# A change to a kernel

A Trainium2 kernel in raw Bass. Each change is traced through the code before it is run; then its result is given, and at the end why.

## The inputs

From the reference program:

~~~python
D_MODEL = 1024
BATCH = 1
SEQ = 1024
DEPTH = 2
DEC_BATCH = 1
DEC_SEQ = 256
PAST_LEN = 128
N_MIXERS = 2
N_CONV_LAYERS = (DEPTH + 1) // 2
N_ATTN_LAYERS = DEPTH // 2
CONV_WIDTH = 31
N_HEADS = 16
HEAD_DIM = D_MODEL // N_HEADS
N_KV_HEADS = 4
GROUP = N_HEADS // N_KV_HEADS
WINDOW = 128
BLOCK = 128
D_FF = 2752
FFN_CONV_WIDTH = 3
LN_EPS = 1e-5
NEG_BIG = -1e30
DEEPNORM_ALPHA = (2.0 * DEPTH) ** 0.25
DEEPNORM_BETA = (8.0 * DEPTH) ** -0.25
kernel_name = "hybrid_conformer_swa_convffn_encoder"
_drawn_inputs = setup_inputs
def setup_inputs(seed: int = 0) -> dict:
    key = jax.random.key(seed)
    ks = jax.random.split(key, 32)
    D, F, KVD = D_MODEL, D_FF, N_KV_HEADS * HEAD_DIM
    nA, nB = N_CONV_LAYERS, N_ATTN_LAYERS
    def nrm(k, shape, scale):
        return jax.random.normal(k, shape, jnp.float32) * scale
    def gain(k, shape):
        return 1.0 + nrm(k, shape, 0.02)
    beta = DEEPNORM_BETA
    w_k = nrm(ks[10], (nB, D, KVD), D ** -0.5)
    w_v = nrm(ks[11], (nB, D, KVD), D ** -0.5 * beta)
    return {
        "x_prompt": nrm(ks[0], (BATCH, SEQ, D), 1.0),
        "x_sample": nrm(ks[1], (DEC_BATCH, DEC_SEQ, D), 1.0),
        "conv_w_pw1": nrm(ks[2], (nA, D, 2 * D), D ** -0.5),
        "conv_b_pw1": nrm(ks[3], (nA, 2 * D), 0.02),
        "conv_w_dw": nrm(ks[4], (nA, CONV_WIDTH, D), CONV_WIDTH ** -0.5),
        "conv_b_dw": nrm(ks[5], (nA, D), 0.02),
        "conv_norm_g": gain(ks[6], (nA, D)),
        "conv_norm_b": nrm(ks[7], (nA, D), 0.02),
        "conv_w_pw2": nrm(ks[8], (nA, D, D), D ** -0.5 * beta),
        "conv_b_pw2": nrm(ks[9], (nA, D), 0.02),
        "attn_w_q": nrm(ks[12], (nB, D, N_HEADS * HEAD_DIM), D ** -0.5),
        "attn_w_kv": jnp.concatenate([w_k, w_v], axis=-1),
        "attn_w_o": nrm(ks[13], (nB, N_HEADS * HEAD_DIM, D), D ** -0.5 * beta),
        "attn_sink": nrm(ks[14], (nB, N_HEADS), 0.5),
        "ffn_w_up": nrm(ks[15], (DEPTH, D, 2 * F), D ** -0.5),
        "ffn_w_dw": nrm(ks[16], (DEPTH, FFN_CONV_WIDTH, 2 * F), FFN_CONV_WIDTH ** -0.5),
        "ffn_b_dw": nrm(ks[17], (DEPTH, 2 * F), 0.02),
        "ffn_w_down": nrm(ks[18], (DEPTH, F, D), F ** -0.5 * beta),
        "ln_mix_g": gain(ks[19], (DEPTH, D)),
        "ln_mix_b": nrm(ks[20], (DEPTH, D), 0.02),
        "ln_ffn_g": gain(ks[21], (DEPTH, D)),
        "ln_ffn_b": nrm(ks[22], (DEPTH, D), 0.02),
    }
def setup_inputs(seed=0):
    import zlib
    import numpy as np
    out = dict(_drawn_inputs(seed))
    spreads = {}
    factors = {'conv_b_pw1': 8.0,
     'conv_b_dw': 6.591,
     'conv_norm_g': 22.647,
     'conv_norm_b': 24.206,
     'conv_b_pw2': 21.607,
     'attn_sink': 8.0,
     'ffn_b_dw': 6.666}
    for name, (base, spread) in spreads.items():
        noise = np.random.default_rng([zlib.crc32(name.encode()), seed]).standard_normal(out[name].shape)
        drawn = base * np.exp(spread * noise) if base else spread * noise
        out[name] = __import__('jax').numpy.asarray(drawn.astype(out[name].dtype))
    for name, factor in factors.items():
        out[name] = (out[name] * factor).astype(out[name].dtype)
    return out
~~~

## The kernel

This version passes the check below. Parts that the changes do not touch are left out, as marked.

~~~python
from contextlib import ExitStack
import concourse.bass as bass
from concourse import mybir
F32 = mybir.dt.float32
F32R = mybir.dt.float32r
I32 = mybir.dt.int32
ALU = mybir.AluOpType
ACT = mybir.ActivationFunctionType
AX_X = mybir.AxisListType.X
P = 128
HALF = 512
RAW = 4
RING = 8
class Count:
# ... lines 15 to 18 left out
    def one(self):
        self.n += 1
        return 1
    def now(self):
        return self.loop + self.n
    def rounds(self, engine, count, body):
        before = self.n
# ... lines 26 to 32 left out
def trunk(nc, w, out_prompt, out_sample, residual_dram):
    D = w["x_prompt"].shape[2]
    S0, S1 = w["x_prompt"].shape[1], w["x_sample"].shape[1]
    T = S0 + S1
    TT = T // P
    KT = D // P
    T0 = S0 // P
    TAPS = w["conv_w_dw"].shape[1]
    PAD = TAPS // 2
    NKV = 4
    NH = w["attn_sink"].shape[1]
    GROUP = NH // NKV
    HD = D // NH
    KVD = NKV * HD
    F = w["ffn_w_down"].shape[1]
    FT = F // P
    FR = F - FT * P
    DEPTH = w["ffn_w_up"].shape[0]
    ALPHA = (2.0 * DEPTH) ** 0.25
    EPS = 1e-5
    SLOPES = [2.0 ** (-8.0 * (h + 1) / NH) for h in range(NH)]
# ... lines 54 to 56 left out
    GROUPS = (FT - 1) // 2
    assert 2 * GROUPS + 1 == FT and GROUPS % 2 == 0
    CONV_COLS = 2 * FT + 1
    UNIT = 2
# ... lines 61 to 64 left out
    B_KV = B_FFN0 + N_FFN
    B_Q = B_KV + 8
    B_O = B_Q + KT * UNIT
    B_FFN1 = B_O + 2 * KT
    N_PIECES = B_FFN1 + N_FFN
    FFN_BASE = [B_FFN0, B_FFN1]
    with ExitStack() as ctx:
        def sb(name, shape, dt=F32, where=ctx):
            return where.enter_context(nc.sbuf_tensor(name, shape, dt))
        def sem(name):
            return ctx.enter_context(nc.semaphore(name))
# ... lines 76 to 78 left out
        raw = sb("raw_pieces", [P, RAW, HALF])
        WH = sb("w_hi", [P, RING, HALF], F32R)
        WL = sb("w_lo", [P, RING, HALF], F32R)
        ident = sb("ident", [P, P])
        ffn_tab = sb("ffn_conv_table", [P, DEPTH, 4, CONV_COLS])
# ... lines 84 to 91 left out
        sink = sb("sink_rows", [P, NH])
        with ExitStack() as a:
            glu = sb("glu", [P, PAD + S0 + PAD + S1 + PAD], where=a)
            acc = sb("conv_acc", [P, S0 + PAD + S1], where=a)
            sig = sb("sigmoid", [P, HALF], where=a)
            normed = sb("conv_normed", [P, 2, D], where=a)
            act_out = sb("conv_silu", [P, 2, KT, P], where=a)
        with ExitStack() as a:
            ffn_rows = sb("ffn_rows", [CONV_COLS, DEPTH, 4, P], where=a)
            conv_rows = sb("conv_rows", [TAPS, D], where=a)
            chan_rows = sb("chan_rows", [5 * KT, P], where=a)
            dist_i = sb("distance_int", [P, 3 * P], I32, where=a)
        with ExitStack() as a:
            gain = sb("gain_rows", [P, D], where=a)
            shift = sb("shift_rows", [P, D], where=a)
            HH = sb("h_hi", [P, 2, T], F32R, where=a)
            HL = sb("h_lo", [P, 2, T], F32R, where=a)
            gu_raw = sb("gate_up_raw", [P, 2, 1 + S0 + 1 + S1 + 1], where=a)
            g_conv = sb("gate_conv", [P, HALF + 1], where=a)
            u_conv = sb("up_conv", [P, HALF + 1], where=a)
        with ExitStack() as a:
            sb("gain_below", [P, D], where=a)
            sb("shift_below", [P, D], where=a)
            pw2_bias = sb("pw2_bias_rows", [P, D], where=a)
# ... lines 116 to 130 stand in the diff
        raw_landed = [sem(f"raw_landed{i}") for i in range(RAW)]
        piece_hi = sem("piece_hi")
        piece_split = sem("piece_split")
        piece_used = sem("piece_used")
        x_landed = [sem(f"x_landed{i}") for i in range(TT)]
        tables_landed = sem("tables_landed")
        consts_ready = sem("consts_ready")
        pool_step = sem("pool_step")
        pool_passed = sem("pool_passed")
        tab_turned = sem("tables_turned")
        tab_kept = sem("tables_kept")
        vec_step = sem("vec_step")
# ... lines 143 to 171 left out
        ffn_conv = sem("ffn_conv_done")
        ffn_gc = sem("ffn_gate_ready")
        ffn_silu = sem("ffn_silu_ready")
        ffn_h = sem("ffn_h_ready")
        down_done = sem("ffn_down_done")
        down_kept = sem("ffn_down_kept")
        qkv_done = sem("qkv_done")
        qkv_kept = sem("qkv_kept")
        score_done = sem("score_done")
# ... lines 181 to 187 stand in the diff
        av_hi = sem("av_hi")
        av_lo = sem("av_lo")
        block = ctx.enter_context(nc.Block())
        x_rows = [w["x_prompt"][0, t * P:(t + 1) * P, :] for t in range(T0)] + \
                 [w["x_sample"][0, t * P:(t + 1) * P, :] for t in range(TT - T0)]
        out_rows = [out_prompt[0, t * P:(t + 1) * P, :] for t in range(T0)] + \
                   [out_sample[0, t * P:(t + 1) * P, :] for t in range(TT - T0)]
        residual_rows = [residual_dram[t * P:(t + 1) * P, :] for t in range(TT)]
        def cols(t):
            return slice(t * P, (t + 1) * P)
        transfers = [1] * N_PIECES
        for p in [*range(B_Q, B_FFN1), *(b + 12 * GROUPS + 4 + h for b in FFN_BASE for h in range(2))]:
            transfers[p] = 2
        def landed(p):
            return 16 * sum(transfers[p % RAW:p + 1:RAW])
        @block.sync
        def _(sp):
# ... lines 205 to 207 left out
            def column_piece(p, mat, col, half, n=4, width=P, earlier=0):
                view = mat.rearrange("(k p) f -> p k f", p=P)
                slot_free(p, earlier)
                sp.dma_start(raw[:, p % RAW, :].rearrange("p (k f) -> p k f", f=width),
                             view[:, n * half:n * (half + 1), bass.ds(col, width)]
                             ).then_inc(raw_landed[p % RAW], 16)
            def paired_piece(p, view, half):
                slot_free(p)
                for s in range(2):
                    dst = raw[:, p % RAW, :].rearrange("p (k s f) -> p k s f", k=4, s=2)
                    sp.dma_start(dst[:, :, s, :], view[:, 4 * half:4 * half + 4, s, :]
# ... lines 219 to 233 left out
            for n in range(2):
                for k in range(KT):
                    row_piece(B_PW2 + n * KT + k, w["conv_w_pw2"][0, cols(k), n * HALF:(n + 1) * HALF])
            def ffn_pieces(layer):
                up, down, base = w["ffn_w_up"][layer], w["ffn_w_down"][layer], FFN_BASE[layer]
                with sp.Fori(0, GROUPS // 2) as i:
                    for g in range(2):
# ... lines 241 to 244 left out
                        for j in range(4):
                            row_piece(base + 12 * g + 8 + j,
                                      down[bass.ds(i * 4 * P + (2 * g + j % 2) * P, P),
                                           (j // 2) * HALF:(j // 2 + 1) * HALF], earlier=i * 24)
                p = base + 12 * GROUPS
                for j in range(4):
                    column_piece(p + j, up, (FT - 1) * P + (j // 2) * F, j % 2)
                rest = up.rearrange("(k p) (s f) -> p k s f", p=P, s=2)[:, :, :, FT * P:F]
                for half in range(2):
                    paired_piece(p + 4 + half, rest, half)
                for j in range(4):
                    n = j // 2
                    if j % 2 == 0:
                        row_piece(p + 6 + j, down[(FT - 1) * P:FT * P, n * HALF:(n + 1) * HALF])
                    else:
                        row_piece(p + 6 + j, down[FT * P:F, n * HALF:(n + 1) * HALF], height=FR)
# ... lines 261 to 265 left out
            q_cols = w["attn_w_q"][0].rearrange("(k p) (rr s r d) -> p k rr s r d", p=P, rr=2, s=2, r=GROUP)
            for c in range(KT):
                for half in range(2):
                    paired_piece(B_Q + 2 * c + half, q_cols[:, :, c // GROUP, :, c % GROUP, :], half)
            o_rows = w["attn_w_o"][0].rearrange("(rr s r d) n -> rr s r d n", rr=2, s=2, r=GROUP)
            for n in range(2):
                for k in range(KT):
                    p = B_O + n * KT + k
                    slot_free(p)
                    for s in range(2):
                        sp.dma_start(raw[s * HD:(s + 1) * HD, p % RAW, :],
# ... lines 277 to 282 stand in the diff
            pool.memset(ident[:], 0.0).then_inc(pool_step, step.one())
            pool.wait_ge(pool_step, step.now())
            pool.affine_select(out=ident[:], in_=ident[:], compare_op=ALU.not_equal, fill=1.0, base=0,
                               pattern=[[-1, P]], channel_multiplier=1).then_inc(consts_ready, 1)
            pool.memset(eps[:], EPS).then_inc(consts_ready, 1)
            def split(p, landed_value, used_value):
                pool.wait_ge(raw_landed[p % RAW], landed_value)
                if used_value is not None:
                    pool.wait_ge(piece_used, used_value)
                pool.sem_inc(pool_passed, 1)
                pool.tensor_copy(WH[:, p % RING, :], raw[:, p % RAW, :]).then_inc(piece_hi, 1)
            def split_low(p, hi_value):
                pool.wait_ge(piece_hi, hi_value)
                pool.tensor_tensor(WL[:, p % RING, :], raw[:, p % RAW, :], WH[:, p % RING, :].bitcast(F32),
                                   ALU.subtract).then_inc(piece_split, 1)
            pool.iota(dist_i[:], pattern=[[-1, 3 * P]], base=P, channel_multiplier=1).then_inc(pool_step, step.one())
            pool.wait_ge(pool_step, step.now())
            pool.tensor_copy(dist[:], dist_i[:]).then_inc(pool_step, step.one())
            pool.wait_ge(pool_step, step.now())
            pool.affine_select(out=dist[:], in_=dist[:], compare_op=ALU.is_ge, fill=FAR, base=0,
                               pattern=[[1, 3 * P]], channel_multiplier=-1).then_inc(pool_step, step.one())
            pool.wait_ge(pool_step, step.now())
            pool.affine_select(out=dist[:], in_=dist[:], compare_op=ALU.is_ge, fill=FAR, base=2 * P,
                               pattern=[[-1, 3 * P]], channel_multiplier=1).then_inc(consts_ready, 1)
            for p in range(RING):
                split(p, landed(p), None)
                split_low(p, p + 1)
            def stretch(first, end):
                rounds = (end - first) // RING
                per = 16 * (RING // RAW) * transfers[first]
                if rounds > 1:
                    with pool.Fori(0, rounds) as i:
                        for p in range(first, first + RING):
                            split(p, i * per + landed(p), i * RING + p - RING + 1)
                            split_low(p, i * RING + p + 1)
                    first += rounds * RING
# ... lines 319 to 348 stand in the diff
            def product(out, left, right, first, last, uses=0):
                mm = pe.matmul(out, left[0], right[0], start=first, stop=False)
                if owed[0]:
                    mm.then_inc(piece_used, 1)
                pe.matmul(out, left[0], right[1], start=False, stop=False)
                owed[0] = bool(uses)
                return pe.matmul(out, left[1], right[0], start=False, stop=last)
            def rounds(count, body):
                body(0, True)
                with pe.Fori(1, count) as i:
                    body(i, False)
            def wblock(p, k):
                s = (p + k // 4) % RING
# ... lines 362 to 365 left out
            def turn_tile(use, t):
                for half in range(2):
                    b = 2 * TT * use + 2 * t + half
                    if b >= 4:
                        pe.wait_ge(turned_lo, b - 3)
                    for j in range(4):
                        mm = pe.transpose(bank[b % 4][:, cols(j)], y[:, t, cols(4 * half + j)], ident[:])
                    mm.then_inc(turned, 1)
# ... lines 374 to 378 left out
            pe.wait_ge(tables_landed, 16 * N_TABLE_DMAS)
            for layer in range(DEPTH):
                for tap in range(4):
                    o = (4 * layer + tap) * CONV_COLS
                    mm = pe.transpose(bank[4][:, o:o + CONV_COLS], ffn_rows[:, layer, tap, :],
                                      ident[0:CONV_COLS, 0:CONV_COLS])
            mm.then_inc(tab_turned, 1)
            for k in range(KT):
                mm = pe.transpose(bank[5][:, k * TAPS:(k + 1) * TAPS], conv_rows[:, cols(k)],
                                  ident[0:TAPS, 0:TAPS])
            mm.then_inc(tab_turned, 1)
            pe.transpose(bank[6][:, 0:5 * KT], chan_rows[:, :], ident[0:5 * KT, 0:5 * KT]).then_inc(tab_turned, 1)
            def back_tile(t):
# ... lines 392 to 394 left out
                for k in range(KT):
                    mm = pe.transpose(bank[4 + 2 * (t % 2) + k // 4][:, cols(k % 4)], normed[:, t % 2, cols(k)],
                                      ident[:])
                mm.then_inc(cn_turned, 1)
            def pair_chunk(p, left, right, c0, n, last_chunk):
                for b, q in ((left, p), (right, p + UNIT)):
                    for k in range(KT):
                        mm = product(bank[b][:, 0:n], wblock(q, k), xpart(k, c0, n),
# ... lines 403 to 416 left out
            for again in range(2):
                for t in range(TT):
# ... lines 419 to 423 left out
                    for k in range(KT):
                        mm = pe.transpose(bank[2 * (u % 2) + k // 4][:, cols(k % 4)], conv[:, k, cols(t)],
                                          ident[:])
                    mm.then_inc(ct_turned, 1)
# ... lines 428 to 430 left out
            def out_projection(base, use):
                for n in range(2):
                    for t0, t1 in BLOCKS:
                        for k in range(KT):
                            p = base + n * KT + k
                            pe.wait_ge(piece_split, p + 1)
                            for t in range(t0, t1):
                                before = bank_before(n * TT + t)
                                if k == 0 and before is not None:
                                    pe.wait_ge(proj_kept, N_PROJ * use + before + 1)
                                mm = product(bank[t % 8][:, :], xpart(k, t * P, P),
                                             (WH[:, p % RING, :], WL[:, p % RING, :]),
                                             k == 0, k == KT - 1, uses=(t == TT - 1))
                                if k == KT - 1:
                                    mm.then_inc(proj_done, 1)
            pe.wait_ge(silu_lo, TT)
            out_projection(B_PW2, 0)
            def ffn(layer, use):
                base = FFN_BASE[layer]
                f0, d0 = 3 * FT_ALL * layer, N_DOWN * layer
# ... lines 451 to 459 left out
                def down_bank(p, i, m, t, n, h0, rows, first):
                    if n == 0:
                        pe.wait_ge(ffn_h, f0 + h0 + H_CHUNK[t] + 1 + i * 12)
                    if not first or m >= 4:
                        pe.wait_ge(down_kept, d0 + m - 3 + i * 40)
                    for j in range(2):
                        q = p + 2 * n + j
                        r = rows[j]
                        mm = product(bank[4 + m % 4][:, :], (HH[0:r, j, cols(t)], HL[0:r, j, cols(t)]),
                                     (WH[0:r, q % RING, :], WL[0:r, q % RING, :]),
                                     j == 0, j == 1, uses=(t == TT - 1))
                    mm.then_inc(down_done, 1)
# ... lines 472 to 484 left out
                for ch, (c0, n) in enumerate(CHUNKS):
                    pe.wait_ge(ffn_raw, f0 + s + 3 + ch - 1)
                    b = 2 * ((s + 3 + ch) % 2)
                    for k in range(KT):
                        mm = product(bank[b][:, 0:n], wblock(p + 4, k), xpart(k, c0, n),
                                     k == 0, k == KT - 1, uses=(ch == 2 and k % 4 == 3))
                    mm.then_inc(ffn_up, 1)
                pe.wait_ge(piece_split, p + 10)
                for t in range(TT):
                    for n in range(2):
                        down_bank(p + 6, 0, 20 * GROUPS + 2 * t + n, t, n, s + 3, (P, FR), False)
                    if layer + 1 < DEPTH and t >= 2:
                        pe.wait_ge(ln_ready, TT * use + t - 1)
                        turn_tile(use + 1, t - 2)
                if layer + 1 < DEPTH:
# ... lines 500 to 502 left out
            def turn_after_projection(use):
                for t in range(TT):
                    pe.wait_ge(ln_ready, TT * (use - 1) + t + 1)
                    if t == 0:
                        pe.wait_ge(proj_kept, N_PROJ * (1 if use == 1 else 2))
# ... lines 508 to 515 left out
            def channel_projection(p):
                nonlocal unit
                pe.wait_ge(piece_split, p + 2)
                for ch, (c0, n) in enumerate(CHUNKS):
                    take_bank()
                    for k in range(KT):
                        mm = product(bank[unit % 4][:, 0:n], wblock(p, k), xpart(k, c0, n),
                                     k == 0, k == KT - 1, uses=(ch == 2 and k % 4 == 3))
                    mm.then_inc(qkv_done, 1)
# ... lines 525 to 528 left out
            for t in range(TT):
                take_bank()
                for k in range(KT):
                    q, c = (B_KV + 4 + k // 2) % RING, slice((k % 2) * KVD, (k % 2 + 1) * KVD)
                    mm = product(bank[unit % 4][:, 0:KVD], xpart(k, t * P, P), (WH[:, q, c], WL[:, q, c]),
                                 k == 0, k == KT - 1, uses=(t == TT - 1 and k % 2 == 1))
                mm.then_inc(qkv_done, 1)
                unit += 1
            for c in range(KT):
                channel_projection(B_Q + 2 * c)
            def scores(i):
                n, rr, par = ATT[i]
                kb = key_blocks(n)
# ... lines 542 to 573 stand in the diff
            ffn(1, 3)
        def ffn_groups(layer):
            return 3 * FT_ALL * layer, N_DOWN * layer
        @block.scalar
        def _(act):
            def rounds(count, body):
                body(0, True)
                with act.Fori(1, count) as i:
                    body(i, False)
            for t in range(TT):
                act.dma_start(y[:, t, :], x_rows[t]).then_inc(x_landed[t], 16)
            for layer in range(DEPTH):
                for first_row, col in ((0, 0), (FT, F)):
                    for taps, src in ((slice(0, 3), w["ffn_w_dw"][layer]), (slice(3, 4), w["ffn_b_dw"][layer:layer + 1])):
                        act.dma_start(ffn_rows[first_row:first_row + FT, layer, taps, :],
                                      src[:, col:col + FT * P].rearrange("t (f p) -> f t p", p=P)
                                      ).then_inc(tables_landed, 16)
                        d0 = 0 if col == 0 else FR
                        act.dma_start(ffn_rows[2 * FT:2 * FT + 1, layer, taps, d0:d0 + FR],
                                      src[:, col + FT * P:col + F].rearrange("t (f p) -> f t p", p=FR)
# ... lines 594 to 599 left out
            act.dma_start(sink[:], w["attn_sink"][0:1, :].to_broadcast([P, NH])).then_inc(tables_landed, 16)
            def keep_hi(use, t):
                for half in range(2):
                    b = 2 * TT * use + 2 * t + half
                    act.wait_ge(turned, b + 1)
                    act.activation(XH[:, 4 * half:4 * half + 4, cols(t)],
                                   bank[b % 4][:].rearrange("p (k t) -> p k t", t=P), ACT.Copy
                                   ).then_inc(turned_hi, 1)
            def load_gains(which, layer, bias=None):
# ... lines 609 to 611 left out
                if bias is not None:
                    act.dma_start(pw2_bias[:], bias.to_broadcast([P, D])).then_inc(gains_landed, 16)
            def deviation(ln, t):
                act.wait_ge(var_ready, TT * ln + t + 1)
                act.activation(std[:, t:t + 1], mv[:, t, 1:2], ACT.Sqrt, bias=eps[:, 0:1]).then_inc(std_ready, 1)
            def keep_tile(use, t):
                keep_hi(use, t)
                act.activation(y[:, t, :], y[:, t, :], ACT.Copy, scale=ALPHA).then_inc(scaled, 1)
# ... lines 620 to 622 left out
            def pw1_round(i, first):
                for c in range(2):
                    for ch, (c0, n) in enumerate(CHUNKS):
# ... lines 626 to 630 left out
                        act.activation(sig[:, 0:n], bank[2 * (s % 2) + 1][:, 0:n], ACT.Sigmoid,
                                       bias=chan[:, 4, bass.ds(i * 2 + c, 1)]).then_inc(sig_ready, 1)
            rounds(KT // 2, pw1_round)
            act.wait_ge(conv_var, 1)
            act.activation(std[:, :], mv[:, :, 1], ACT.Sqrt, bias=eps[:, 0:1]).then_inc(conv_std, 1)
            for t in range(TT):
# ... lines 637 to 639 left out
                for k in range(KT):
                    ins = act.activation(act_out[:, t % 2, k, :], bank[4 + 2 * (t % 2) + k // 4][:, cols(k % 4)],
                                         ACT.Silu, bias=chan[:, 2, k:k + 1], scale=chan[:, 1, k:k + 1])
                ins.then_inc(silu_ready, 1)
                act.wait_ge(silu_ready, t + 1)
                act.activation(XH[:, :, cols(t)], act_out[:, t % 2, :, :], ACT.Copy).then_inc(silu_hi, 1)
# ... lines 646 to 652 left out
            def ffn(layer, use):
                f0, _ = ffn_groups(layer)
                act.wait_ge(ln_ready, TT * use)
                load_gains("ffn", layer)
                def chunk(i, s, ch, first, narrow=False):
# ... lines 658 to 661 left out
                    for part in range(1 if narrow else 2):
                        ins = act.activation(gu_raw[:, part, col:col + n], bank[2 * (s % 2) + part][:, 0:n],
                                             ACT.Copy)
                    ins.then_inc(ffn_raw, 1)
                    act.wait_ge(ffn_gc, f0 + s + 1 + i * 12)
                    n, rows = CONV_CHUNKS[ch][1], FR if narrow else P
# ... lines 668 to 671 left out
                rounds(GROUPS // 2, two_groups)
                for s in range(6 * GROUPS, 6 * GROUPS + 6):
                    chunk(0, s, s % 3, False, narrow=s >= 6 * GROUPS + 3)
                if layer + 1 < DEPTH:
# ... lines 676 to 694 left out
            def keep(out, n, scale=1.0):
                nonlocal unit
                act.wait_ge(qkv_done, unit + 1)
                act.activation(out, bank[unit % 4][:, 0:n], ACT.Copy, scale=scale).then_inc(qkv_kept, 1)
                unit += 1
            for c in range(2):
                for c0, n in CHUNKS:
                    keep(k_sb[:, c, c0:c0 + n], n)
            for t in range(TT):
                keep(v_sb[:, t, :], KVD)
            act.wait_ge(res_stored, 16 * TT)
            for c in range(KT):
                for c0, n in CHUNKS:
# ... lines 708 to 733 stand in the diff
            load_gains("mix", 1)
            for t in range(TT):
                deviation(2, t)
            for t in range(TT):
                keep_tile(3, t)
            ffn(1, 3)
        @block.vector
        def _(dve):
            vs = Count()
            def keep_lo(use, t):
                for half in range(2):
                    b = 2 * TT * use + 2 * t + half
                    dve.wait_ge(turned_hi, b + 1)
                    k = slice(4 * half, 4 * half + 4)
                    dve.tensor_tensor(XL[:, k, cols(t)], bank[b % 4][:].rearrange("p (k t) -> p k t", t=P),
                                      XH[:, k, cols(t)].bitcast(F32), ALU.subtract).then_inc(turned_lo, 1)
            def norm_stats(ln, t, written):
                dve.wait_ge(*written)
                for half in range(2):
                    dve.bn_stats(stats[:, t % 2, half, :], y[:, t, half * HALF:(half + 1) * HALF]
                                 ).then_inc(vec_step, vs.one())
                dve.wait_ge(vec_step, vs.now())
                dve.bn_aggr(mv[:, t, :], stats[:, t % 2, :, :]).then_inc(var_ready, 1)
            def norm_apply(ln, t):
                dve.wait_ge(std_ready, TT * ln + t + 1)
                dve.reciprocal(rstd[:, t:t + 1], std[:, t:t + 1]).then_inc(vec_step, vs.one())
                dve.wait_ge(vec_step, vs.now())
                dve.wait_ge(var_ready, TT * ln + t + 1)
                dve.tensor_scalar(y[:, t, :], y[:, t, :], mv[:, t, 0:1], rstd[:, t:t + 1], ALU.subtract,
                                  ALU.mult).then_inc(vec_step, vs.one())
                dve.wait_ge(gains_landed, GAINS_BY[ln])
                dve.wait_ge(vec_step, vs.now())
                dve.tensor_tensor(y[:, t, :], y[:, t, :], gain[:], ALU.mult).then_inc(vec_step, vs.one())
                dve.wait_ge(vec_step, vs.now())
                dve.tensor_tensor(y[:, t, :], y[:, t, :], shift[:], ALU.add).then_inc(ln_ready, 1)
# ... lines 769 to 771 left out
            dve.tensor_copy(ffn_tab[:].rearrange("p l t c -> p (l t c)"), bank[4][:, 0:4 * DEPTH * CONV_COLS]
                            ).then_inc(tab_kept, 1)
            dve.wait_ge(tab_turned, 2)
            dve.tensor_copy(conv_tab[:].rearrange("p k t -> p (k t)"), bank[5][:, 0:KT * TAPS]).then_inc(tab_kept, 1)
            dve.wait_ge(tab_turned, 3)
            dve.tensor_copy(chan[:].rearrange("p v k -> p (v k)"), bank[6][:, 0:5 * KT]).then_inc(tab_kept, 1)
            dve.memset(glu[:], 0.0).then_inc(vec_step, vs.one())
            dve.wait_ge(vec_step, vs.now())
            dve.wait_ge(tab_kept, 3)
            GLU_COL = [PAD, PAD + HALF, PAD + S0 + PAD]
            LONG = S0 + PAD + S1
            def conv_round(i, first):
                for c in range(2):
                    for ch, (c0, n) in enumerate(CHUNKS):
                        s = 3 * c + ch
                        dve.wait_ge(sig_ready, i * 6 + s + 1)
                        dve.scalar_tensor_tensor(
                            out=glu[:, GLU_COL[ch]:GLU_COL[ch] + n], in0=bank[2 * (s % 2)][:, 0:n],
                            scalar=chan[:, 3, bass.ds(i * 2 + c, 1)], in1=sig[:, 0:n],
                            op0=ALU.add, op1=ALU.mult).then_inc(glu_done, 1)
                    dve.wait_ge(glu_done, i * 6 + 3 * c + 3)
                    tap = lambda k: conv_tab[:, bass.ds(i * 2 + c, 1), k]
                    dve.tensor_scalar(acc[:], glu[:, 0:LONG], tap(0), chan[:, 0, bass.ds(i * 2 + c, 1)],
                                      ALU.mult, ALU.add).then_inc(vec_step, vs.one())
                    for k in range(1, TAPS - 1):
                        dve.wait_ge(vec_step, vs.now())
                        dve.scalar_tensor_tensor(out=acc[:], in0=glu[:, k:k + LONG], scalar=tap(k), in1=acc[:],
                                                 op0=ALU.mult, op1=ALU.add).then_inc(vec_step, vs.one())
                    dve.wait_ge(vec_step, vs.now())
                    k = TAPS - 1
                    for c0, n, a0 in ((0, S0, 0), (S0, S1, S0 + PAD)):
                        ins = dve.scalar_tensor_tensor(
                            out=conv[:, bass.ds(i * 2 + c, 1), c0:c0 + n], in0=glu[:, a0 + k:a0 + k + n],
                            scalar=tap(k), in1=acc[:, a0:a0 + n], op0=ALU.mult, op1=ALU.add)
                    ins.then_inc(conv_done, 1)
                    dve.wait_ge(conv_done, i * 2 + c + 1)
            vs.rounds(dve, KT // 2, conv_round)
            for t in range(TT):
                dve.wait_ge(ct_turned, t + 1)
                dve.bn_stats(stats[:, t % 2, 0, :], bank[2 * (t % 2)][:]).then_inc(vec_step, vs.one())
                dve.bn_stats(stats[:, t % 2, 1, :], bank[2 * (t % 2) + 1][:]).then_inc(ct_read, 1)
                dve.wait_ge(vec_step, vs.now())
                dve.wait_ge(ct_read, t + 1)
                dve.bn_aggr(mv[:, t, :], stats[:, t % 2, :, :]).then_inc(vec_step, vs.one())
            dve.wait_ge(vec_step, vs.now())
            dve.engine_nop().then_inc(conv_var, 1)
            dve.wait_ge(conv_std, 1)
            dve.reciprocal(rstd[:], std[:]).then_inc(vec_step, vs.one())
            dve.wait_ge(vec_step, vs.now())
# ... lines 821 to 824 left out
            for t in range(TT):
# ... lines 826 to 828 left out
                for half in range(2):
                    ins = dve.tensor_scalar(normed[:, t % 2, half * HALF:(half + 1) * HALF],
                                            bank[2 * (t % 2) + half][:], mv[:, t, 0:1], rstd[:, t:t + 1],
                                            ALU.subtract, ALU.mult)
                ins.then_inc(cn_ready, 1)
# ... lines 834 to 836 left out
            def out_projection(use, ln, biased):
                for n in range(2):
                    for t in range(TT):
# ... lines 840 to 842 left out
                        dve.wait_ge(proj_done, N_PROJ * use + m + 1)
                        half = slice(n * HALF, (n + 1) * HALF)
# ... lines 845 to 850 left out
                        if biased:
                            dve.wait_ge(gains_landed, GAINS_BY[ln])
                            dve.wait_ge(*written)
                            dve.tensor_tensor(y[:, t, :], y[:, t, :], pw2_bias[:], ALU.add
                                              ).then_inc(vec_step, vs.one())
# ... lines 856 to 862 left out
            def ffn(layer, use):
                f0, d0 = ffn_groups(layer)
                for col in (0, 1 + S0, 1 + S0 + 1 + S1):
                    dve.memset(gu_raw[:, :, col:col + 1], 0.0).then_inc(vec_step, vs.one())
                dve.wait_ge(vec_step, vs.now())
                def conv3(out, part, ch, col, last_sem, rows=P):
                    _, n, a0 = CONV_CHUNKS[ch]
                    tab = lambda tap: ffn_tab[:, layer, tap, col]
                    dve.tensor_scalar(out[:, 0:n], gu_raw[:, part, a0:a0 + n], tab(0), tab(3), ALU.mult,
                                      ALU.add).then_inc(vec_step, vs.one())
                    for tap in (1, 2):
                        dve.wait_ge(vec_step, vs.now())
                        ins = dve.scalar_tensor_tensor(
                            out=out[:, 0:n], in0=gu_raw[:, part, a0 + tap:a0 + tap + n], scalar=tab(tap),
                            in1=out[:, 0:n], op0=ALU.mult, op1=ALU.add)
                        if tap == 1:
                            ins.then_inc(vec_step, vs.one())
                    ins.then_inc(last_sem, 1)
                def split_hidden(i, s, ch, slot, rows):
                    c0, n, _ = CONV_CHUNKS[ch]
                    dve.wait_ge(ffn_silu, f0 + s + 1 + i * 12)
                    dve.wait_ge(ffn_conv, f0 + s + 1 + i * 12)
                    u, hi, lo = u_conv[0:rows, 0:n], HH[0:rows, slot, c0:c0 + n], HL[0:rows, slot, c0:c0 + n]
                    dve.tensor_tensor(u, g_conv[0:rows, 0:n], u, ALU.mult).then_inc(vec_step, vs.one())
                    dve.wait_ge(vec_step, vs.now())
                    dve.tensor_copy(hi, u).then_inc(vec_step, vs.one())
                    dve.wait_ge(vec_step, vs.now())
                    dve.tensor_tensor(lo, u, hi.bitcast(F32), ALU.subtract).then_inc(ffn_h, 1)
# ... lines 891 to 898 left out
                def add_down(i, m, t, n):
                    dve.wait_ge(down_done, d0 + m + 1 + i * 40)
                    half = slice(n * HALF, (n + 1) * HALF)
                    dve.tensor_tensor(y[:, t, half], y[:, t, half], bank[4 + m % 4][:], ALU.add
                                      ).then_inc(down_kept, 1)
                def two_groups(i, first):
                    for g in range(2):
                        for f in range(2):
                            for ch in range(3):
                                done = None if first and g == 0 else d0 + 20 * g + i * 40
# ... lines 909 to 914 left out
                vs.rounds(dve, GROUPS // 2, two_groups)
                s = 6 * GROUPS
                for ch in range(3):
                    chunk(0, s + ch, ch, 0, FT - 1, d0 + 20 * GROUPS)
                for ch in range(3):
                    n = CONV_CHUNKS[ch][1]
                    dve.wait_ge(ffn_raw, f0 + s + 3 + ch + 1)
                    conv3(g_conv, 0, ch, slice(2 * FT, 2 * FT + 1), ffn_conv)
# ... lines 923 to 926 left out
                turning = layer + 1 < DEPTH
                for t in range(TT):
                    for n in range(2):
                        add_down(0, 20 * GROUPS + 2 * t + n, t, n)
                    norm_stats(use, t, (down_kept, d0 + 20 * GROUPS + 2 * t + 2))
# ... lines 932 to 937 left out
                    if turning:
                        keep_lo(use + 1, t)
            out_projection(0, 0, True)
            ffn(0, 1)
            dve.wait_ge(tables_landed, 16 * N_TABLE_DMAS)
            dve.wait_ge(consts_ready, 3)
            dve.scalar_tensor_tensor(out=dist[:], in0=dist[:], scalar=-1.0, in1=dist[:], op0=ALU.mult,
                                     op1=ALU.max).then_inc(vec_step, vs.one())
            dve.wait_ge(vec_step, vs.now())
# ... lines 947 to 981 stand in the diff
            def heads_low(i):
                n, rr, par = ATT[i]
                dve.wait_ge(av_hi, i + 1)
# ... lines 985 to 995 stand in the diff
            out_projection(1, 2, False)
            ffn(1, 3)
_INS = ["x_prompt", "x_sample", "conv_w_pw1", "conv_b_pw1", "conv_w_dw", "conv_b_dw", "conv_norm_g",
        "conv_norm_b", "conv_w_pw2", "conv_b_pw2", "attn_w_q", "attn_w_kv", "attn_w_o", "attn_sink",
        "ffn_w_up", "ffn_w_dw", "ffn_b_dw", "ffn_w_down", "ln_mix_g", "ln_mix_b", "ln_ffn_g", "ln_ffn_b"]
def kernel(**inputs):
    import numpy as _np
    import concourse.bacc as _bacc
    from concourse import mybir as _mybir
# ... lines 1005 to 1020 left out
~~~

## The check

Each version is built for the chip and then run in the instruction-level simulator with its race detector on. The run must end, and the outputs must be finite and agree with the reference within bounds. A version can fail by a data race, a semaphore race, a deadlock, NaN or inf, wrong values, a read of memory that it has not written, or a refusal by the build. The simulator fills memory that was never written with NaN and refuses most reads of bytes that still belong to an earlier tile.

## Change 1, to the kernel above

~~~diff
--- before.py
+++ after.py
@@ -116,15 +116,12 @@
         with ExitStack() as a:
             k_sb = sb("k", [P, NKV // 2, T], where=a)
             v_sb = sb("v", [P, TT, KVD], where=a)
-            probs = sb("probs", [P, 2, GROUP, 3 * P], where=a)
-            probsT = sb("probs_T", [P, 3, GROUP * P], where=a)
-            smax = sb("score_max", [P, 2, GROUP], where=a)
-            nmax = sb("minus_max", [P, 2, GROUP], where=a)
-            sdif = sb("sink_minus_max", [P, 2, GROUP], where=a)
-            sexp = sb("sink_exp", [P, 2, GROUP], where=a)
-            ssum = sb("exp_sum", [P, 2, GROUP], where=a)
-            sden = sb("denominator", [P, 2, GROUP], where=a)
-            srec = sb("one_over_denominator", [P, 2, GROUP], where=a)
+            probs = sb("probs", [P, 3, GROUP, 3 * P], where=a)
+            probsT = sb("probs_T", [P, 2, GROUP * P], where=a)
+            nmax = sb("minus_max", [P, 3, GROUP], where=a)
+            sexp = sb("sink_exp", [P, 3, GROUP], where=a)
+            ssum = sb("exp_sum", [P, 3, GROUP], where=a)
+            srec = sb("one_over_denominator", [P, 3, GROUP], where=a)
         conv = y[:].rearrange("p t d -> p (t d)").rearrange("p (k t) -> p k t", k=KT)
         q_sb = conv
         bank = [ctx.enter_context(nc.psum_tensor(f"bank{i}", [P, HALF], F32)) for i in range(8)]
@@ -181,7 +178,9 @@
         score_kept = sem("score_kept")
         max_ready = sem("max_ready")
         exp_ready = sem("exp_ready")
+        recip_ready = sem("recip_ready")
         probs_ready = sem("probs_ready")
+        probs_ready_pool = sem("probs_ready_pool")
         probs_turned = sem("probs_turned")
         probs_T_kept = sem("probs_T_kept")
         av_done = sem("av_done")
@@ -277,6 +276,24 @@
                                      o_rows[k // GROUP, s, k % GROUP, :, n * HALF:(n + 1) * HALF]
                                      ).then_inc(raw_landed[p % RAW], 16)
             ffn_pieces(1)
+        ATT = [(n, rr, par) for n in range(TT) for rr in range(2) for par in range(2)]
+        def key_blocks(n):
+            lo, hi = (0, T0) if n < T0 else (T0, TT)
+            return range(max(lo, n - 1), min(hi, n + 2))
+        KEYS_TO = [sum(len(key_blocks(n)) for n, _, _ in ATT[:i]) for i in range(len(ATT) + 1)]
+        SCORE_BANKS = (0, 1, 7)
+        N_TABLE_DMAS = 8 * DEPTH + 6
+        FT_ALL = FT + 1
+        N_DOWN = 20 * (GROUPS + 1)
+        N_PROJ = 2 * TT
+        GAINS_BY = [48, 80, 112, 144]
+        H_CHUNK = [0 if (t + 1) * P < HALF else 1 if t < T0 else 2 for t in range(TT)]
+        CONV_CHUNKS = [(0, HALF - 1, 0), (HALF - 1, HALF + 1, HALF - 1), (S0, S1, S0 + 1)]
+        RAW_COL = [1, 1 + HALF, 1 + S0 + 1]
+        def bank_before(m):
+            same = [b for b in range(m) if b % TT % 8 == m % TT % 8]
+            return same[-1] if same else None
+        BLOCKS = [(0, 4), (4, 8), (8, TT)]
         @block.gpsimd
         def _(pool):
             step = Count()
@@ -319,30 +336,26 @@
                 for p in range(first, end):
                     split(p, landed(p), p - RING + 1)
                     split_low(p, p + 1)
+            def normalise_half(i):
+                nk, b = len(key_blocks(ATT[i][0])) * P, i % 3
+                pool.wait_ge(recip_ready, i + 1)
+                for r in range(GROUP // 2, GROUP):
+                    ins = pool.tensor_scalar(probs[:, b, r, 0:nk], probs[:, b, r, 0:nk], srec[:, b, r:r + 1],
+                                             None, ALU.mult)
+                ins.then_inc(probs_ready_pool, 1)
             rest0, rest1 = (b + 12 * GROUPS + 4 for b in FFN_BASE)
             stretch(RING, rest0)
             stretch(rest0, rest0 + 2)
             stretch(rest0 + 2, B_Q)
-            stretch(B_Q, B_FFN1)
+            stretch(B_Q, B_O)
+            for i in range(len(ATT)):
+                if i < RING:
+                    stretch(B_O + i, B_O + i + 1)
+                normalise_half(i)
+            stretch(B_O + RING, B_FFN1)
             stretch(B_FFN1, rest1)
             stretch(rest1, rest1 + 2)
             stretch(rest1 + 2, N_PIECES)
-        ATT = [(n, rr, par) for n in range(TT) for rr in range(2) for par in range(2)]
-        def key_blocks(n):
-            lo, hi = (0, T0) if n < T0 else (T0, TT)
-            return range(max(lo, n - 1), min(hi, n + 2))
-        N_TABLE_DMAS = 8 * DEPTH + 6
-        FT_ALL = FT + 1
-        N_DOWN = 20 * (GROUPS + 1)
-        N_PROJ = 2 * TT
-        GAINS_BY = [48, 80, 112, 144]
-        H_CHUNK = [0 if (t + 1) * P < HALF else 1 if t < T0 else 2 for t in range(TT)]
-        CONV_CHUNKS = [(0, HALF - 1, 0), (HALF - 1, HALF + 1, HALF - 1), (S0, S1, S0 + 1)]
-        RAW_COL = [1, 1 + HALF, 1 + S0 + 1]
-        def bank_before(m):
-            same = [b for b in range(m) if b % TT % 8 == m % TT % 8]
-            return same[-1] if same else None
-        BLOCKS = [(0, 4), (4, 8), (8, TT)]
         @block.tensor
         def _(pe):
             owed = [False]
@@ -542,32 +555,34 @@
                 half = slice(par * HD, (par + 1) * HD)
                 for r in range(GROUP):
                     u = GROUP * i + r
-                    if u >= 2:
-                        pe.wait_ge(score_kept, u - 1)
-                    pe.matmul(bank[u % 2][:, 0:len(kb) * P], q_sb[half, GROUP * rr + r, cols(n)],
+                    if u >= 3:
+                        pe.wait_ge(score_kept, u - 2)
+                    pe.matmul(bank[SCORE_BANKS[u % 3]][:, 0:len(kb) * P], q_sb[half, GROUP * rr + r, cols(n)],
                               k_sb[half, rr, kb[0] * P:(kb[-1] + 1) * P], start=True, stop=True
                               ).then_inc(score_done, 1)
             pe.wait_ge(qkv_kept, unit)
-            scores(0)
+            for i in range(3):
+                scores(i)
             for i, (n, rr, par) in enumerate(ATT):
-                if i + 1 < len(ATT):
-                    scores(i + 1)
                 kb = key_blocks(n)
                 if i >= 1:
-                    pe.wait_ge(probs_T_kept, i)
+                    pe.wait_ge(probs_T_kept, KEYS_TO[i])
                 pe.wait_ge(probs_ready, i + 1)
+                pe.wait_ge(probs_ready_pool, i + 1)
                 for j in range(len(kb)):
                     for r in range(GROUP):
-                        mm = pe.transpose(bank[2 + j][:, cols(r)], probs[:, i % 2, r, cols(j)], ident[:])
-                mm.then_inc(probs_turned, 1)
+                        mm = pe.transpose(bank[2 + j][:, cols(r)], probs[:, i % 3, r, cols(j)], ident[:])
+                    mm.then_inc(probs_turned, 1)
+                if i + 3 < len(ATT):
+                    scores(i + 3)
                 if i >= 2:
                     pe.wait_ge(av_lo, i - 1)
-                pe.wait_ge(probs_T_kept, i + 1)
                 g = 2 * rr + par
                 for j, b in enumerate(kb):
-                    mm = pe.matmul(bank[5 + i % 2][0:HD, :], v_sb[:, b, g * HD:(g + 1) * HD], probsT[:, j, :],
-                                   start=(j == 0), stop=(j == len(kb) - 1))
-                mm.then_inc(av_done, 1)
+                    pe.wait_ge(probs_T_kept, KEYS_TO[i] + j + 1)
+                    pe.matmul(bank[5 + i % 2][0:HD, :], v_sb[:, b, g * HD:(g + 1) * HD],
+                              probsT[:, (KEYS_TO[i] + j) % 2, :], start=(j == 0), stop=(j == len(kb) - 1)
+                              ).then_inc(av_done, 1)
             pe.wait_ge(av_lo, len(ATT))
             out_projection(B_O, 1)
             turn_after_projection(3)
@@ -708,26 +723,27 @@
                     keep(q_sb[:, c, c0:c0 + n], n, scale=HD ** -0.5)
             def exponentials(i):
                 n, rr, par = ATT[i]
-                nk = len(key_blocks(n)) * P
+                nk, b = len(key_blocks(n)) * P, i % 3
                 act.wait_ge(max_ready, i + 1)
                 for r in range(GROUP):
-                    act.activation(probs[:, i % 2, r, 0:nk], probs[:, i % 2, r, 0:nk], ACT.Exp,
-                                   bias=nmax[:, i % 2, r:r + 1], accum_out=ssum[:, i % 2, r:r + 1])
-                act.activation(sexp[:, i % 2, :], sdif[:, i % 2, :], ACT.Exp).then_inc(exp_ready, 1)
-            exponentials(0)
+                    act.activation(probs[:, b, r, 0:nk], probs[:, b, r, 0:nk], ACT.Exp,
+                                   bias=nmax[:, b, r:r + 1], accum_out=ssum[:, b, r:r + 1])
+                act.activation(sexp[:, b, :], sexp[:, b, :], ACT.Exp).then_inc(exp_ready, 1)
+            for i in range(3):
+                exponentials(i)
             for i, (n, rr, par) in enumerate(ATT):
-                if i + 1 < len(ATT):
-                    exponentials(i + 1)
-                act.wait_ge(probs_turned, i + 1)
-                if i >= 1:
-                    act.wait_ge(av_done, i)
                 for j in range(len(key_blocks(n))):
-                    ins = act.activation(probsT[:, j, :], bank[2 + j][:, :], ACT.Copy)
-                ins.then_inc(probs_T_kept, 1)
-                act.wait_ge(av_done, i + 1)
+                    u = KEYS_TO[i] + j
+                    act.wait_ge(probs_turned, u + 1)
+                    if u >= 2:
+                        act.wait_ge(av_done, u - 1)
+                    act.activation(probsT[:, u % 2, :], bank[2 + j][:, :], ACT.Copy).then_inc(probs_T_kept, 1)
+                act.wait_ge(av_done, KEYS_TO[i + 1])
                 act.activation(XH[par * HD:(par + 1) * HD, GROUP * rr:GROUP * (rr + 1), cols(n)],
                                bank[5 + i % 2][0:HD, :].rearrange("p (k t) -> p k t", t=P), ACT.Copy
                                ).then_inc(av_hi, 1)
+                if i + 3 < len(ATT):
+                    exponentials(i + 3)
             act.wait_ge(av_lo, len(ATT))
             for t in range(TT):
                 act.dma_start(y[:, t, :], residual_rows[t]).then_inc(res_landed[t], 16)
@@ -947,35 +963,37 @@
             def biased_scores(i):
                 n, rr, par = ATT[i]
                 kb = key_blocks(n)
-                nk, d0, b = len(kb) * P, (kb[0] - n + 1) * P, i % 2
+                nk, d0, b = len(kb) * P, (kb[0] - n + 1) * P, i % 3
                 h0 = GROUP * (2 * rr + par)
-                if i >= 2:
-                    dve.wait_ge(probs_turned, i - 1)
+                if i >= 3:
+                    dve.wait_ge(probs_turned, KEYS_TO[i - 2])
                 for r in range(GROUP):
                     u = GROUP * i + r
                     dve.wait_ge(score_done, u + 1)
                     dve.scalar_tensor_tensor(out=probs[:, b, r, 0:nk], in0=dist[:, d0:d0 + nk],
-                                             scalar=-SLOPES[h0 + r], in1=bank[u % 2][:, 0:nk],
+                                             scalar=-SLOPES[h0 + r], in1=bank[SCORE_BANKS[u % 3]][:, 0:nk],
                                              op0=ALU.mult, op1=ALU.add).then_inc(score_kept, 1)
                 dve.wait_ge(score_kept, GROUP * (i + 1))
-                dve.tensor_reduce(smax[:, b, :], probs[:, b, :, 0:nk], AX_X, ALU.max).then_inc(vec_step, vs.one())
+                dve.tensor_reduce(nmax[:, b, :], probs[:, b, :, 0:nk], AX_X, ALU.max).then_inc(vec_step, vs.one())
                 dve.wait_ge(vec_step, vs.now())
-                dve.tensor_tensor(smax[:, b, :], smax[:, b, :], sink[:, h0:h0 + GROUP], ALU.max
+                dve.tensor_tensor(nmax[:, b, :], nmax[:, b, :], sink[:, h0:h0 + GROUP], ALU.max
                                   ).then_inc(vec_step, vs.one())
                 dve.wait_ge(vec_step, vs.now())
-                dve.tensor_scalar(nmax[:, b, :], smax[:, b, :], -1.0, None, ALU.mult).then_inc(vec_step, vs.one())
+                dve.tensor_scalar(nmax[:, b, :], nmax[:, b, :], -1.0, None, ALU.mult).then_inc(vec_step, vs.one())
                 dve.wait_ge(vec_step, vs.now())
-                dve.tensor_tensor(sdif[:, b, :], nmax[:, b, :], sink[:, h0:h0 + GROUP], ALU.add
+                dve.tensor_tensor(sexp[:, b, :], nmax[:, b, :], sink[:, h0:h0 + GROUP], ALU.add
                                   ).then_inc(max_ready, 1)
             def normalise(i):
                 n, rr, par = ATT[i]
-                nk, b = len(key_blocks(n)) * P, i % 2
+                nk, b = len(key_blocks(n)) * P, i % 3
                 dve.wait_ge(exp_ready, i + 1)
-                dve.tensor_tensor(sden[:, b, :], ssum[:, b, :], sexp[:, b, :], ALU.add).then_inc(vec_step, vs.one())
+                if i >= 3:
+                    dve.wait_ge(probs_ready_pool, i - 2)
+                dve.tensor_tensor(ssum[:, b, :], ssum[:, b, :], sexp[:, b, :], ALU.add).then_inc(vec_step, vs.one())
                 dve.wait_ge(vec_step, vs.now())
-                dve.reciprocal(srec[:, b, :], sden[:, b, :]).then_inc(vec_step, vs.one())
-                dve.wait_ge(vec_step, vs.now())
-                for r in range(GROUP):
+                dve.reciprocal(srec[:, b, :], ssum[:, b, :]).then_inc(recip_ready, 1)
+                dve.wait_ge(recip_ready, i + 1)
+                for r in range(GROUP // 2):
                     ins = dve.tensor_scalar(probs[:, b, r, 0:nk], probs[:, b, r, 0:nk], srec[:, b, r:r + 1],
                                             None, ALU.mult)
                 ins.then_inc(probs_ready, 1)
@@ -985,11 +1003,14 @@
                 where = slice(par * HD, (par + 1) * HD), slice(GROUP * rr, GROUP * (rr + 1)), cols(n)
                 dve.tensor_tensor(XL[where], bank[5 + i % 2][0:HD, :].rearrange("p (k t) -> p k t", t=P),
                                   XH[where].bitcast(F32), ALU.subtract).then_inc(av_lo, 1)
-            biased_scores(0)
+            for i in range(3):
+                biased_scores(i)
+            normalise(0)
             for i in range(len(ATT)):
                 if i + 1 < len(ATT):
-                    biased_scores(i + 1)
-                normalise(i)
+                    normalise(i + 1)
+                if i + 3 < len(ATT):
+                    biased_scores(i + 3)
                 if i >= 1:
                     heads_low(i - 1)
             heads_low(len(ATT) - 1)
~~~

### Trace

1. Hunks in order.
 - Allocation: `probs` gets 3 slots, `probsT` 2 slots. `smax`, `sdif` and `sden` go; `nmax`, `sexp`, `ssum` and `srec` get 3 slots.
 - Semaphores: `recip_ready` and `probs_ready_pool` are new.
 - Tables: `ATT`, `key_blocks` and the constants move above the gpsimd block; `KEYS_TO` and `SCORE_BANKS = (0, 1, 7)` are new.
 - GpSimd: `normalise_half`; `stretch(B_Q, B_FFN1)` becomes `stretch(B_Q, B_O)`, then a loop mixing single O pieces with halves, then `stretch(B_O + RING, B_FFN1)`.
 - TensorE: three score banks, lookahead of three, `probs_turned` and `av_done` per key block.
 - ScalarE: the same lookahead, `probsT[:, u % 2]`.
 - VectorE: lookahead of three, small ops in place, only rows 0 and 1 normalised.

2. Space, per partition. The attention scope is 10240 + 10240 + 18432 + 4096 + 4*48 = 43200 bytes. The FFN scope is 4096 + 4096 + 10240 + 10240 + 10264 + 2052 + 2052 = 43040. The two share addresses, so the peak grows by about 160 bytes. Printed fixed buffers: 8192 + 16384 + 16384 + 512 + 1376 + 64 = 42912. The names used from left-out allocations (`y`, `XH`, `XL` at 40960 each, `dist` 1536, `conv_tab` 992, `chan` 160, small statistics about 260) bring it to about 168740. Total is about 211940 against the about 208 KiB that the Trainium skill gives as usable. Tight, but it fits, assuming those shapes.

3. Overlaid buffers. `nmax` (from offset 43008) overlaps the end of `u_conv`. Both are written by VectorE, which finishes `ffn(0, 1)` and waits on `vec_step` before the scores. `probs` overlaps `HL` and `gu_raw`; the last `HL` reads are covered by VectorE's `down_done` waits. This closes.

4. Score banks. For unit u, `pe.wait_ge(score_kept, u - 2)` means unit u-3 has been read, and u-3 uses the same bank of the three. For u = 3: bank 0, unit 0 kept. Bank 7's earlier user is the FFN down product, evacuated by `add_down` before the `ln_ready` chain. Banks 2 to 4 (transposes) and 5, 6 (values) are disjoint from 0, 1, 7. This closes.

5. `probs` slots. `biased_scores(3)` writes slot 0 after `probs_turned >= KEYS_TO[1]`, which is 2 (block 0 has two key blocks): both transposes of index 0. TensorE transposes after both `probs_ready` and `probs_ready_pool`, so GpSimd's write to rows 2 and 3 is ordered too. `nmax` and `sexp` slot 0 were read by index 0's exponentials, earlier in the same chain. `srec`: `normalise(3)` waits `probs_ready_pool >= 1`, so half 0 has finished reading. This closes.

6. `probsT`. For u = 2, ScalarE waits `av_done >= 1`, so the product reading slot 0 is complete; TensorE waits `probs_T_kept >= KEYS_TO[i] + j + 1`. With three key blocks, block j = 2 needs the product of j = 0, which among the copies needs only its own. No cycle there. The next transposes wait `probs_T_kept >= KEYS_TO[i]`, so banks 2 to 4 have been read.

7. Lookahead. At trip i, TensorE issues `scores(i + 3)`; VectorE reads them in `biased_scores(i + 3)` after `normalise(i + 1)`. That needs exponentials i+1, which ScalarE issued in its trip i-2 or in the prologue. The value product of i needs `av_lo >= i - 1`, from `heads_low(i - 2)` in VectorE's trip i-1. No cycle among these three engines, provided GpSimd supplies its half.

8. Does GpSimd always supply it? In its loop, for i < 8 it first runs `stretch(B_O + i, B_O + i + 1)`. Here `rounds` is 0, so this is `split(p, landed(p), p - RING + 1)` with p = B_O + i. It contains `pool.wait_ge(piece_used, used_value)` with value B_O + i - 7.
 - i = 0: needs B_O - 7.
 - i = 6: needs B_O - 1.
 - i = 7: needs B_O, that is, every piece up to and including the last Q piece, B_O - 1.

9. Who signals that last piece? `product` does not increment on the product that uses the piece. It sets `owed[0] = bool(uses)`, and the next call of `product` attaches `mm.then_inc(piece_used, 1)` to its first matmul. In `channel_projection`, `uses=(ch == 2 and k % 4 == 3)`: k = 3 marks piece p, paid at k = 4; k = 7 marks piece p + 1, paid at the next projection's first product. For c = 7, k = 7 marks B_O - 1, and no further projection follows.

10. Can anything pay it before attention ends? After `for c in range(KT): channel_projection(B_Q + 2 * c)` come `scores`, `pe.wait_ge(qkv_kept, unit)` and the attention loop. They call `pe.matmul` and `pe.transpose` directly, never `product`. These lines are printed without a gap. The next `product` is in `out_projection(B_O, 1)`, after `pe.wait_ge(av_lo, len(ATT))`.

11. Could the count run ahead by extra increments elsewhere? The printed uses give one mark per piece: V gives four marks at k odd for its four pieces, Q two per column, the down product one per j at t = TT - 1. The left-out parts of the up projections cannot be counted, but the ring wait p - RING + 1 relies on one count per piece. So `piece_used` stands at B_O - 1 during attention.

12. The cycle, with numbers. GpSimd at i = 7 waits for B_O before `normalise_half(7)`, so `probs_ready_pool` stays at 7. TensorE at i = 7 waits `probs_ready_pool >= 8`. `len(ATT)` is 40, so that trip exists. ScalarE waits for `probs_turned` of index 7. VectorE goes on to `normalise(8)`, then `biased_scores(10)` waits for `score_done` and index 7's transposes. `av_lo` never reaches 40, `out_projection` never starts, and the owed increment never comes.

13. The wait is not on data arrival: raw slots free through `piece_split`, and `landed` for O pieces uses `transfers` of 2 as before. The O pieces themselves arrive; only `piece_used` is short by one.

14. Remaining operands. GpSimd's `tensor_scalar` touches `probs` and `srec`, both SBUF, so the no-PSUM rule holds. `tensor_reduce` into `nmax` and the in-place ops are each separated by `vec_step` waits. `stretch(B_Q, B_O)` is two loop rounds at 64 per ring, consistent with `landed`; `stretch(B_O + RING, B_FFN1)` is eight straight pieces.

15. Weighing. Buffers, banks and new semaphores close. The one fault holds on every schedule: the eighth prefetched O piece waits for a release that TensorE postpones until after attention, while attention waits for GpSimd's half behind it. The forecast is a deadlock at attention index 7.

Verdict before the run: it deadlocks (chance of passing: 4 in 100).

### Result

The version deadlocked.

~~~text
DeadlockException: Deadlock detected!
simulate(): machine quiescent with 40 timeline(s) still parked — deadlock:
  core 0 I-11464: parked on SemWait { wait: SyncWait { sync_type: semaphore, id: 177, ant_name: Some("probs_turned"), wait_mode: sem_ge_imm, wait_value: Some(18), wait_reg: None }, receive_overhead_ns: 4 }
  core 0 I-1171: parked on SemWait { wait: SyncWait { sync_type: semaphore, id: 106, ant_name: Some("piece_used"), wait_mode: sem_ge_imm, wait_value: Some(202), wait_reg: None }, receive_overhead_ns: 8 }
  core 0 I-15283: parked on SemWait { wait: SyncWait { sync_type: semaphore, id: 177, ant_name: Some("probs_turned"), wait_mode: sem_ge_imm, wait_value: Some(20), wait_reg: None }, receive_overhead_ns: 11 }
  core 0 I-492: parked on SemWait { wait: SyncWait { sync_type: semaphore, id: 105, ant_name: Some("piece_split"), wait_mode: sem_ge_imm, wait_value: Some(210), wait_reg: None }, receive_overhead_ns: 0 }
  core 0 I-6775: parked on SemWait { wait: SyncWait { sync_type: semaphore, id: 176, ant_name: Some("probs_ready_pool"), wait_mode: sem_ge_imm, wait_value: Some(8), wait_reg: None }, receive_overhead_ns: 29 }
[cut]
~~~

## Trying a fix

Steps 8 to 12 found it. `piece_used` 202 equals B_O; `probs_ready_pool` 8 is TensorE at index 7; `probs_turned` 18 and 20 are ScalarE and VectorE; 210 on `piece_split` is likely SyncE's. The printed list is cut. Piece B_O + 7 must come after all halves.

~~~diff
--- before.py
+++ after.py
@@ -350,8 +350,8 @@
             stretch(B_Q, B_O)
             for i in range(len(ATT)):
-                if i < RING:
+                if i < RING - 1:
                     stretch(B_O + i, B_O + i + 1)
                 normalise_half(i)
-            stretch(B_O + RING, B_FFN1)
+            stretch(B_O + RING - 1, B_FFN1)
             stretch(B_FFN1, rest1)
             stretch(rest1, rest1 + 2)
~~~

The last prefetch, B_O + 6, needs only B_O - 1 releases, which the projections pay. Piece B_O + 7 now waits after the last half, and the first product of `out_projection` pays its release before TensorE needs that piece. The second stretch has nine pieces, so it stays straight and the order is unchanged. The risk left is a race later in attention that the deadlock hid; the slot, bank and semaphore waits recount without a gap. Chance of passing: 90 in 100.

The patched version passed the check.

The run confirms that the patched version ends with right outputs in the simulator; it was not run on a chip. The patch cures the fault and gives up one of eight O pieces split during attention. "must come after all halves" holds only while `out_projection` pays the release: the first transpose of the attention loop, which has no increment of its own, could carry the owed `piece_used` instead, with `owed[0]` cleared. That version was not run. The `piece_split` reading rests on left-out lines.

## Why change 1 failed

The deciding rule is in `product`: a release rides on the first matmul of the next `product` call, so a plain `pe.matmul` or `pe.transpose` never pays it. The first kernel owed the same count through attention, but nothing there depended on GpSimd, so its wait could last until the out projection. A chip would hang too: the Trainium skill's hang page lists unsatisfiable semaphore waits as a cause.

The trace in hindsight. Steps 8 to 12 decided it, and they hold.

Step 13 is too broad: "The O pieces themselves arrive". A waiter is parked on `piece_split` 210, likely the sync queue's slot wait for p = 213. On that reading 202 to 212 were issued, 11 of 16, and 213 to 217 were not. The piece that mattered, 209, was among the issued ones.

Step 2 rested on sizes of left-out allocations; the build accepted the space. Step 11 rested on left-out use marks; the unmet wait on `piece_used` supports its count. Step 13's slot rule is also left out.

Steps 3 to 7 found no fault in the buffers, banks and lookahead; the patched version ran through attention and passed.

To carry over. When work that a consumer needs is queued behind prefetches on one in-order engine, compute each prefetch's release value and find the instruction that pays it. Where a release is carried by the next call of a helper, check that this call can be reached without the work queued behind the prefetch.
